# A change to a kernel

A Trainium2 kernel in raw Bass. Each change is traced through the code before it is run; then its result is given, and at the end why.

## The inputs

From the reference program:

~~~python
D_MODEL = 1024
BATCH = 1
SEQ = 1024
DEPTH = 1
D_MIX = D_MODEL
D_CONV = D_MIX // 2
CONV_GROUPS = 8
D_GLA = D_MIX - D_CONV
GLA_HEADS = 4
HEAD_V = D_GLA // GLA_HEADS
HEAD_K = HEAD_V // 2
D_GLA_K = GLA_HEADS * HEAD_K
GATE_RANK = 16
GATE_NORMALIZER = 16.0
CHUNK = 64
D_FF = 2816
CONV_WIDTH = 3
EPS = 1e-6
SPLIT_SIZES = (D_CONV, D_CONV, D_CONV,
               D_GLA_K, D_GLA_K, D_GLA, D_GLA,
               GATE_RANK, GATE_RANK)
D_IN = sum(SPLIT_SIZES)
N_MIXERS = 2
RMS_EPS = 1e-6
MLA_HEADS = 8
QK_NOPE_DIM = 128
QK_ROPE_DIM = 64
V_HEAD_DIM = 128
Q_LORA_RANK = 384
KV_LORA_RANK = 256
ROPE_THETA = 10000.0
Q_BLOCK = 128
MLA_WIDTH = MLA_HEADS * V_HEAD_DIM
MLA_QK_DIM = QK_NOPE_DIM + QK_ROPE_DIM
MLA_IN_WIDTH = Q_LORA_RANK + KV_LORA_RANK + QK_ROPE_DIM + MLA_WIDTH
HYENA_WIDTH = D_MODEL
HYENA_ORDER = 2
SHORT_CONV = 3
POS_EMB_DIM = 33
POS_BANDS = (POS_EMB_DIM - 1) // 2
FILTER_HIDDEN = 64
N_DIRS = 2
DECAY_TARGET = 1e-2
FAST_DECAY_PCT = 0.3
def setup_inputs(seed=0):
    out = dict(first_inputs(seed))
    for name, value in second_inputs(seed + 1).items():
        if name != "x":
            out[name + "_2"] = value
    return out
def setup_inputs(seed=0):
    import zlib
    import numpy as np
    out = dict(_drawn_inputs(seed))
    spreads = {}
    factors = {'gate_bias_fwd': 4.613,
     'gate_bias_bwd': 4.299,
     'l0_norm_2': 8.0,
     'l0_q_norm_2': 8.0,
     'l0_kv_norm_2': 8.0,
     'final_norm_2': 5.9}
    for name, (base, spread) in spreads.items():
        noise = np.random.default_rng([zlib.crc32(name.encode()), seed]).standard_normal(out[name].shape)
        drawn = base * np.exp(spread * noise) if base else spread * noise
        out[name] = jnp.asarray(drawn.astype(out[name].dtype))
    for name, factor in factors.items():
        out[name] = (out[name] * factor).astype(out[name].dtype)
    return out
~~~

## The kernel

This version passes the check below. Parts that the changes do not touch are left out, as marked.

~~~python
from contextlib import ExitStack
import concourse.bass as bass
from concourse import mybir
ACT = mybir.ActivationFunctionType
ALU = mybir.AluOpType
AX = mybir.AxisListType
F32 = mybir.dt.float32
F32R = mybir.dt.float32r
U8 = mybir.dt.uint8
P = 128
T = 1024
HT = 512
D = 1024
KT = D // P
TT = T // P
FF = 2816
FT = FF // P
HEADS = 4
CH = 64
NCH = T // CH
DMA = 16
EPS = 1e-6
MH = 8
ROPE = 64
QR, KVR = 384, 256
QT, KVT = QR // P, KVR // P
CT = QT + KVT
SOFT = (P + ROPE) ** -0.5
RING = 3
STG = 2
U_CONV = 13
U_OUT = 25
U_FF = 33
U_LOOP = U_FF + 4
U_L0 = 99
# ... lines 36 to 42 stand in the diff
E_L0 = E_OUT + KT
E_LAST = E_L0 + 14
GLA_AT = {0: "scores0", 2: "scores1", 4: "keys", 6: "values", 10: "sums", 21: "output", 23: "norm"}
C_PRE, C_POST, C_FPRE, C_FPOST, C_L0, C_FIN = (KT * n for n in range(6))
C_CN = 6 * KT
C_HN = C_CN + CT
C_BIAS = C_HN + 1
C_CA = C_BIAS + HEADS
C_CF = C_CA + 12
C_LOW = C_CF + 6 * FT
NC = C_LOW + 1
LINE_PAD = 88
def block_kernel(nc, xT, w_units, cols, w_gate, cos_t, sin_t, ident_t, mask_t, outT):
    ctx = ExitStack()
    with ctx:
        def sem(name):
            return ctx.enter_context(nc.semaphore(name))
        def sb(name, shape, dt=F32):
            return ctx.enter_context(nc.sbuf_tensor(name, shape, dt))
        def over(*tensors):
            with ExitStack() as s:
                return [s.enter_context(nc.sbuf_tensor(*t)) for t in tensors]
        mix = nc.dram_tensor("mix", (12 * P, T), F32, kind="Internal").ap()
        resid1 = nc.dram_tensor("resid1", (KT, P, T), F32, kind="Internal").ap()
        resid2 = nc.dram_tensor("resid2", (KT, P, T), F32, kind="Internal").ap()
        gates = nc.dram_tensor("gates", (MH, P, T), F32, kind="Internal").ap()
        heads = nc.dram_tensor("heads", (MH, P, T), F32, kind="Internal").ap()
        col = sb("col", [P, NC])
        idn = sb("idn", [P, P])
        ones = sb("ones", [P, P])
        epsc = sb("epsc", [P, 2])
        mask = sb("mask", [P, 2, HT], U8)
        stat = sb("stat", [P, 4, 4])
        dec = sb("dec", [P, 2, NCH])
        sb("to_line", [P, LINE_PAD])
        wstage = sb("wstage", [P, STG, 8, P])
        wh = sb("wh", [P, RING, 8, P], F32R)
        wl = sb("wl", [P, RING, 8, P], F32R)
        rstd = sb("rstd", [P, T])
        root = sb("root", [P, T])
        sq = sb("sq", [P, 2, T])
        xin, = over(("xin", [P, KT, T], F32))
        ko, vt, ki, kq, gc, qi, conv, prod = over(
            ("ko", [P, T], F32), ("vt", [P, T], F32), ("ki", [P, T], F32), ("kq", [P, T], F32),
            ("gc", [P, T], F32), ("qi", [P, T], F32), ("conv", [P, T], F32), ("prod", [P, T], F32))
        yo, = over(("yo", [P, KT, T], F32))
        ch, gspill = over(("ch", [P, CT, T], F32R), ("gspill", [P, 3, T], F32))
        _c, qnh, qnl, qps = over(("pad2", [P, CT, T], F32), ("qnh", [P, 2, HT], F32R),
                                 ("qnl", [P, 2, HT], F32R), ("qps", [P, 2, HT], F32R))
        sb("region1", [P, 8 * T])
        hh, hl = over(("hh", [P, KT, T], F32R), ("hl", [P, KT, T], F32R))
        ybh, ybl = over(("ybh", [P, 4, T], F32R), ("ybl", [P, 4, T], F32R))
        pth, ptl, vh, vl, pp = over(
            ("pth", [P, TT, HT], F32R), ("ptl", [P, TT, HT], F32R), ("vh", [P, TT, 2 * P], F32R),
            ("vl", [P, TT, 2 * P], F32R), ("pp", [P, 4, T], F32))
        y3, res = over(("y3", [P, KT, T], F32), ("res", [P, KT, T], F32))
        sb("region2", [P, 16 * T])
        yah, yal, cum, m01, lr, wg = over(
            ("yah", [P, 4, T], F32R), ("yal", [P, 4, T], F32R), ("cum", [P, HEADS, T], F32),
            ("m01", [P, T], F32), ("lr", [32, T], F32), ("wg", [32, HEADS, P], F32))
        spill, _y, sgo, _z, spv, scf, scb = over(
            ("spill", [P, 3, T], F32), ("pad3", [P, 4, T], F32), ("sgo", [P, T], F32), ("pad4", [P, HEADS, T], F32),
# ... lines 105 to 122 left out
        def in_slot(n):
            return wh[:, n], wl[:, n]
# ... lines 125 to 137 left out
        w_high, w_split, w_act = sem("w_high"), sem("w_split"), sem("w_act")
        unit_done = sem("unit_done")
        col_in, const_in, x_in = sem("col_in"), sem("const_in"), [sem(f"x_in{k}") for k in range(KT)]
        ones_set, m01_set, pad_set = sem("ones_set"), sem("m01_set"), sem("pad_set")
# ... lines 142 to 150 left out
        exp_q, exp_k, to_last, exp_last = sem("exp_q"), sem("exp_k"), sem("to_last"), sem("exp_last")
        qi_ready, ki_ready, to_first = sem("qi_ready"), sem("ki_ready"), sem("to_first")
# ... lines 153 to 156 left out
        oroot, o_norm, yb_hi, yb_lo = sem("oroot"), sem("o_norm"), sem("yb_hi"), sem("yb_lo")
# ... lines 158 to 203 left out
        def _(sync):
# ... lines 205 to 215 left out
            before, main = (U_OUT + RING) // STG, (NU - STG) // STG
# ... lines 217 to 232 left out
            def load_go(h):
                sync.wait_ge(spilled[2], (h + 1) * DMA)
                if h == HEADS - 1:
                    sync.wait_ge(qi_ready, HEADS)
                else:
                    sync.wait_ge(o_norm, 3 * h)
                sync.dma_start((kq if h == HEADS - 1 else sgo)[:, :],
                               mix[(3 * h + 2) * P:(3 * h + 3) * P, :]).then_inc(g_in[h == HEADS - 1], DMA)
            for u in range(STG, U_CONV):
# ... lines 242 to 244 left out
            load_unit(U_CONV)
            load_q(0)
            for u in range(U_CONV + 1, U_CONV + 4):
                load_unit(u)
            for h in range(HEADS):
                if h + 1 < HEADS:
# ... lines 251 to 255 left out
                load_unit(U_CONV + 3 * h + 4)
                load_unit(U_CONV + 3 * h + 5)
                if h + 1 < HEADS:
                    load_q(h + 1)
                load_unit(U_CONV + 3 * h + 6)
                if h + 1 < HEADS:
                    load_v(h + 1)
            load_unit(U_OUT + 4)
# ... lines 264 to 273 left out
            first, second = (U_FF + 3) // STG, (U_L0 + 3) // STG
            with sync.Fori(before, first) as i:
                pairs_of_loads(i)
            residual(1, xT, resid1, U_FF + 5)
            load(U_FF + 6, (U_FF + 6) % STG, U_FF + 6 - STG + 1)
# ... lines 279 to 286 left out
                sync.wait_ge(fin_half, k + 1)
                sync.dma_start(outT[k, :, 0:HT], y3[:, k, 0:HT]).then_inc(out_half, DMA)
            sync.wait_ge(out_half, KT * DMA)
        @block.gpsimd
        def _(pool):
            pool.memset(ones[:, :], 1.0)
            pool.memset(epsc[:, 1:2], EPS * CH)
            pool.memset(epsc[:, 0:1], EPS).then_inc(ones_set, 1)
            pool.memset(m01[:, :], 1.0).then_inc(m01_set, 1)
            pool.wait_ge(m01_set, 1)
            chunks = m01[:, :].rearrange("p (n c) -> p n c", c=CH)
            pool.memset(chunks[0:CH, :, 0:1], 0.0).then_inc(m01_set, 1)
            pool.wait_ge(m01_set, 2)
            pool.memset(chunks[CH:P, :, CH - 1:CH], 0.0).then_inc(m01_set, 1)
            pool.wait_ge(m01_set, 3)
            def split(s, place, loaded, used, highs):
                high, low = place
                pool.wait_ge(w_loaded[s], loaded)
                if used is not None:
                    pool.wait_ge(unit_done, used)
                pool.tensor_tensor(high, wstage[:, s], ones[:, :].unsqueeze(1).to_broadcast([P, 8, P]),
                                   ALU.mult).then_inc(w_high, 1)
                pool.wait_ge(w_high, highs)
                pool.tensor_tensor(low, wstage[:, s], high.bitcast(F32), ALU.subtract).then_inc(w_split, 1)
            def low_part(u, place):
                high, low = place
                pool.wait_ge(w_act, BY_ACT.index(u) + 1)
                pool.tensor_tensor(low, wstage[:, u % STG], high.bitcast(F32), ALU.subtract).then_inc(w_split, 1)
            def split_into(u, place, used):
                split(u % STG, place, DMA * (u // STG + 1), used, u + 1 - sum(v < u for v in BY_ACT))
            def split_one(u, shift=0):
                split_into(u, in_slot((u + shift) % RING), u - RING + 1 if u >= RING else None)
            def split_six(i, shift=0, by_act=0):
                for j in range(6):
                    split(j % STG, in_slot((j + shift) % RING), i * (3 * DMA) + DMA * (j // STG + 1),
                          i * 6 + (j - RING + 1), i * 6 + (j + 1 - by_act))
            def key_differences(h):
                c3 = cum[:, h, :].rearrange("p (n c) -> p n c", c=CH)
                ko3 = ko[:, :].rearrange("p (n c) -> p n c", c=CH)
                pool.wait_ge(cum_ready, 2 * h + 2)
                if h:
                    pool.wait_ge(kv_done, h)
                for rows, last, signal in ((slice(0, CH), CH - 1, to_first), (slice(CH, P), 0, to_last)):
                    pool.tensor_tensor(ko3[rows], c3[rows, :, last:last + 1].to_broadcast([CH, NCH, CH]),
                                       c3[rows], ALU.subtract).then_inc(signal, 1)
                    pool.wait_ge(to_first, h + 1)
            def keys_out(h):
                pool.wait_ge(k_in, 2 * DMA * (h + 1))
                pool.wait_ge(exp_last, h + 1)
                pool.tensor_tensor(ko[:, :], kq[:, :], ko[:, :], ALU.mult).then_inc(kout_ready, 1)
            def keys_in(h):
                pool.wait_ge(k_in, 2 * DMA * (h + 1))
                pool.wait_ge(exp_k, h + 1)
                pool.tensor_tensor(ki[:, :], kq[:, :], ki[:, :], ALU.mult).then_inc(ki_ready, 1)
            def queries(h):
                pool.wait_ge(q_in, 2 * DMA * (h + 1))
                pool.wait_ge(exp_q, h + 1)
                pool.tensor_tensor(qi[:, :], kq[:, :], qi[:, :], ALU.mult).then_inc(qi_ready, 1)
# ... lines 345 to 355 stand in the diff
                if h + 1 < HEADS:
                    keys_in(h + 1)
                split_one(U_CONV + 3 * h + 3)
                if h + 1 < HEADS:
                    key_differences(h + 1)
                    keys_out(h + 1)
                split_one(U_CONV + 3 * h + 4)
                if h + 1 < HEADS:
                    queries(h + 1)
            split_one(U_OUT + 2)
            for h in range(HEADS - 1):
# ... lines 367 to 373 stand in the diff
            split_into(U_FF + 1, EXTRA[0], U_OUT + 1)
            split_into(U_FF + 2, in_slot(1), U_FF - 1)
            pool.wait_ge(h_lo, 2 * KT)
            low_part(U_FF + 3, in_slot(2))
            pool.wait_ge(h_lo, 3 * KT)
# ... lines 379 to 385 stand in the diff
                low_part(U_L0 + 1 + j, EXTRA[j])
            for m in range(KT - 1):
                pool.wait_ge(fsq_ready, KT + m + 1)
                if m:
                    pool.wait_ge(acc_step2, m)
                    pool.tensor_tensor(root[:, HT:T], root[:, HT:T], sq[:, m % 2, HT:T], ALU.add).then_inc(acc_step2, 1)
                else:
                    pool.tensor_tensor(root[:, HT:T].rearrange("p (a b) -> p a b", b=P),
                                       sq[:, 0, HT:T].rearrange("p (a b) -> p a b", b=P),
                                       ones[:, :].unsqueeze(1).to_broadcast([P, HT // P, P]),
                                       ALU.mult).then_inc(acc_step2, 1)
            for u in range(U_L0 + 3, U_L0 + 5):
                pool.wait_ge(h_lo, (u - U_L0 + 1) * KT)
                low_part(u, in_slot(u % RING))
# ... lines 400 to 406 stand in the diff
            for k in range(KT):
                pool.wait_ge(y_scaled, k + 1)
                pool.tensor_tensor(y3[:, k, 0:HT], y3[:, k, 0:HT], rstd[:, 0:HT], ALU.mult).then_inc(fin_half, 1)
        @block.tensor
        def _(pe):
            SPLIT = ((wh, 0), (wh, 1), (wl, 0))
            def products(out, wslot, b, x, xk, start, stop):
                for n, (w, part) in enumerate(SPLIT):
                    for half in range(2):
                        t = slice(half * HT, half * HT + HT)
                        mm = pe.matmul(out[:, t], w[:, wslot, b, :], x[part][:, xk, t],
                                       start=start and n == 0, stop=stop and n == 2)
                return mm
            def unit(out, wslot, x):
                for k in range(KT):
                    mm = products(out, wslot, k, x, k, k == 0, k == KT - 1)
                mm.then_inc(unit_done, 1)
            def first_units(wslots):
                for k in range(KT):
                    pe.wait_ge(h_lo, k + 1)
                    for j, wslot in enumerate(wslots):
                        mm = products(slot(j), wslot, k, (hh, hl), k, k == 0, k == KT - 1)
                        if k == KT - 1:
                            mm.then_inc(unit_done, 1)
                pe.wait_ge(sq_used, KT - 1)
                sums(slot(3), root[:, :]).then_inc(norm_sum, 1)
            def half_products(out, parts, k, half, start, stop):
                t = slice(half * HT, half * HT + HT)
                for m, (w, part) in enumerate(((0, 0), (0, 1), (1, 0))):
                    mm = pe.matmul(out, parts[w][:, k, :], (hh, hl)[part][:, k, t], start=start and m == 0,
                                   stop=stop and m == 2)
                return mm
            def units_by_halves(n, base, places, free):
                for half in range(2):
                    t = slice(half * HT, half * HT + HT)
                    for k in range(KT):
                        pe.wait_ge(h_lo, KT + halves_before(n, half) + k + 1)
                        for j in range(3):
                            if half == 0 and k == 0:
                                pe.wait_ge(w_split, base + j + 1)
                                if j == 2:
                                    pe.wait_ge(*free)
                            mm = half_products(bank(2 * j + half), places[j], k, half, k == 0, k == KT - 1)
                            if half and k == KT - 1:
                                mm.then_inc(unit_done, 1)
                    pe.wait_ge(sq_used, KT - 1 + (2 * n - 1 + half) * (KT - 2))
                    pe.matmul(bank(6 + half), ones[:, :], root[:, t], start=True, stop=False)
                    pe.wait_ge(sq_ready, KT + halves_before(n, half) + KT)
                    pe.matmul(bank(6 + half), ones[:, :], sq[:, (KT - 1) % 2, t], start=False,
                              stop=True).then_inc(norm_sum, 1)
                pe.wait_ge(w_split, base + 4)
                for half in range(2):
                    pe.wait_ge(root_ready, 2 * n + half)
                    for k in range(KT):
                        mm = half_products(bank(6 + half), places[3], k, half, k == 0, k == KT - 1)
                mm.then_inc(unit_done, 1)
            def sums(out, x, start=True, stop=True):
# ... lines 464 to 467 left out
            def sum_half(half, n, summed, squared):
                t = slice(half * HT, half * HT + HT)
                pe.wait_ge(*summed)
                pe.matmul(bank(n), ones[:, :], root[:, t], start=True, stop=False)
# ... lines 472 to 487 left out
            for u in range(2, U_CONV):
# ... lines 489 to 491 left out
                unit(slot(u % 3), u % RING, H)
# ... lines 493 to 514 left out
            def gla_scores(h, s):
                if s == 0:
                    pe.wait_ge(qi_ready, h + 1)
                    pe.wait_ge(ki_ready, h + 1)
                    pe.wait_ge(*((osq_ready, h) if h else (evac, U_CONV - 1)))
                else:
                    pe.wait_ge(*((oroot, h) if h else (gate_evac, HEADS)))
# ... lines 522 to 556 left out
            for c in range(12):
                for k in range(KT):
# ... lines 559 to 561 left out
                    if k == 0:
                        pe.wait_ge(w_split, U_CONV + c + 1)
                        pe.wait_ge(evac, E_CONV + c - 1 if c else E_CONV - 2)
                    mm = products(slot((c + 1) % 2), (U_CONV + c) % RING, k, H, k, k == 0, k == KT - 1)
                mm.then_inc(unit_done, 1)
            Y = [((yah, yal), k) for k in range(4)] + [((ybh, ybl), k) for k in range(4)]
            def out_unit(m, ks=range(KT)):
                if ks[0] == 0:
                    pe.wait_ge(w_split, m + (U_OUT + 1))
                    pe.wait_ge(*((osq_ready, HEADS) if m == 1 else (evac, E_OUT - 1 if m == 0 else E_OUT + max(m - 2, 0))))
                for k in ks:
# ... lines 573 to 577 left out
                    mm = products(slot((m + 1) % 3), (U_OUT + m) % RING, k, x, xk, k == 0, k == KT - 1)
# ... lines 579 to 585 left out
            pe.wait_ge(w_split, U_FF)
            pe.wait_ge(evac, E_OUT + KT - 3)
            for half in range(2):
                t = slice(half * HT, half * HT + HT)
                for k, (x, xk) in enumerate(Y):
                    if half and k == KT // 2:
                        sum_half(0, 6, (acc_step, KT - 1), (half_tile, 1))
                    for n, (w, part) in enumerate(SPLIT):
                        mm = pe.matmul(bank(4 + half), w[:, (U_FF - 1) % RING, k, :], x[part][:, xk, t],
# ... lines 595 to 597 left out
            units_by_halves(1, U_FF, (in_slot(0), EXTRA[0], in_slot(1), in_slot(2)), (evac, E_L0))
            def down(base, buf, groups, wslot=(U_LOOP + 6) % RING):
                pe.wait_ge(w_split, base + 2)
                pe.wait_ge(a_lo, groups * 2 + 2)
                for m in range(KT):
                    if not isinstance(groups, int) or groups or m >= 2:
                        pe.wait_ge(down_evac, groups * KT + (m - 1))
                    for kk in range(2):
                        mm = products(slot(2 + m % 2), (wslot + kk) % RING, m, (ah, al), 2 * buf + kk,
# ... lines 607 to 611 left out
            def ff_group(i, d, first):
                base = i * 12 + (U_LOOP + 6 * d)
                for j in range(4):
                    pe.wait_ge(w_split, base + (j + 1))
                    pe.wait_ge(up_evac, j + 1 if first and j < 2 else i * 8 + (4 * (1 + d) + j - 1))
                    unit(slot(j % 2), (U_LOOP + 2 + j) % RING, H)
# ... lines 618 to 623 left out
            def last_down(half, m, kks):
                t = slice(half * HT, half * HT + HT)
                for kk in kks:
                    for n, (w, part) in enumerate(SPLIT):
                        mm = pe.matmul(bank(4 + m % 4), w[:, (U_LOOP + 62 + kk) % RING, m, :],
                                       (ah, al)[part][:, kk, t], start=kk == 0 and n == 0, stop=kk == 1 and n == 2)
                return mm
            pe.wait_ge(w_split, U_L0 - 1)
# ... lines 632 to 635 left out
            pe.wait_ge(w_split, U_L0)
# ... lines 637 to 650 left out
            units_by_halves(2, U_L0, (in_slot(2), EXTRA[0], EXTRA[1], in_slot(0)), (down_evac, 12 * KT))
            for j in range(4, len(L0_SLOTS)):
                pe.wait_ge(w_split, U_L0 + j + 1)
                pe.wait_ge(evac, E_L0 + 1 + max(n for n in range(j) if L0_SLOTS[n] == L0_SLOTS[j]))
                unit(slot(L0_SLOTS[j]), j % RING, H)
                if j in (8, 9):
# ... lines 657 to 661 left out
                    sums(slot(3), (acc, root)[j - 8][:, :]).then_inc(csum_done, 1)
# ... lines 663 to 672 left out
            def piece(number, kind, bk, out_before, pair, par):
# ... lines 674 to 680 left out
                if kind[0] == "K":
                    mm = project(bank(bk), u % RING, 2 * QT, (QT, QT + 1), half)
                elif kind[0] == "N":
                    mm = project(bank(bk), u % RING, 0, range(QT), half)
                elif kind[0] == "R":
                    mm = project(bank(bk), u % RING, QT, range(QT), half)
                else:
                    for n in range(2):
                        tok = slice((2 * half + n) * P, (2 * half + n + 1) * P)
                        for k in range(KVT):
                            for m, (x, w) in enumerate(((ch, wh), (cl, wh), (ch, wl))):
                                mm = pe.matmul(bank(bk)[:, 2 * P * n:2 * P * n + 2 * P], x[:, QT + k, tok],
                                               w[:, u % RING, 2 * k:2 * k + 2, :],
# ... lines 694 to 751 left out
            def last_products(m, k, halves=(0, 1)):
                for n in range(3):
                    w, part = SPLIT[n]
                    for half in halves:
                        t = slice(half * HT, half * HT + HT)
                        mm = pe.matmul(slot(m % 3)[:, t], w[:, (U_LAST + m) % RING, k, :], head_parts(k)[part][:, t],
# ... lines 758 to 797 left out
        def _(act):
# ... lines 799 to 804 left out
            def high_and_square(src, gain, k, t, used):
# ... lines 806 to 808 left out
                act.activation(sq[:, k % 2, t] if k else root[:, t], src, ACT.Square).then_inc(sq_ready, 1)
            def weight_high(u, place, used):
                act.wait_ge(w_loaded[u % STG], DMA * (u // STG + 1))
                act.wait_ge(unit_done, used)
                act.activation(place[0], wstage[:, u % STG], ACT.Copy).then_inc(w_act, 1)
            def take_root(out, src, count, eps, signal):
                act.activation(out, src, ACT.Sqrt, bias=epsc[:, eps:eps + 1], scale=1.0 / count).then_inc(signal, 1)
            def half_roots(half, n, count):
                act.wait_ge(half_sum, count)
                take_root(root[:, half * HT:half * HT + HT], bank(n), D, 0, half_root)
# ... lines 819 to 824 left out
            take_root(root[:, :], slot(3), D, 0, root_ready)
            def gate_logs(g):
# ... lines 827 to 832 left out
                act.activation(root[:, :], z, ACT.Abs).then_inc(gate_fn, 1)
                act.wait_ge(gate_fn, 3 * g + 1)
                act.activation(root[:, :], root[:, :], ACT.Exp, scale=-1.0).then_inc(gate_fn, 1)
                act.wait_ge(gate_fn, 3 * g + 2)
                act.activation(root[:, :], root[:, :], ACT.Ln, bias=1.0).then_inc(gate_fn, 1)
            def decay_last(h):
# ... lines 839 to 844 left out
                act.wait_ge(to_last, h + 1)
# ... lines 846 to 854 left out
            for u in range(1, U_CONV):
# ... lines 856 to 863 left out
                if u == U_CONV - 3:
# ... lines 865 to 869 left out
                act.activation(conv[:, :], prod[:, :], ACT.Copy,
                               scale=col[:, C_CA + 3 * j + 1:C_CA + 3 * j + 2]).then_inc(conv_mid, 1)
            def conv_high(j):
                act.wait_ge(conv_sum, j * 3 + 3)
                act.activation(yah[:, j, :], conv[:, :], ACT.Copy).then_inc(ya_hi, 1)
            def turned_kv(h):
                act.wait_ge(kt_done, h + 1)
                act.activation(kot[:, :], slot(2), ACT.Copy).then_inc(kot_ready, 1)
                act.wait_ge(vt_done, h + 1)
                act.activation(vv[:, :], slot(3), ACT.Copy).then_inc(vv_ready, 1)
            def head_root(h):
                act.wait_ge(osum_done, h + 1)
                if h:
                    act.wait_ge(o_norm, 3 * h - 1)
                take_root(root[:, :], slot(3), P, 1, oroot)
            def head_output(h):
                act.wait_ge(o_done, h + 1)
                act.activation(cum[:, h, :], slot(2), ACT.Copy)
                if h:
                    act.wait_ge(osum_done, h)
                act.activation(sq[:, 0, :], slot(2), ACT.Square).then_inc(osq_ready, 1)
            def output_high(h):
                act.wait_ge(o_norm, 3 * h + 3)
                act.activation(ybh[:, h, :], cum[:, h, :], ACT.Copy).then_inc(yb_hi, 1)
            for h in range(HEADS):
                if h:
                    head_root(h - 1)
                if h + 1 < HEADS:
                    decay_k(h + 1)
                if h == 1:
                    for s in spilled:
                        act.wait_ge(s, 4 * DMA)
                if h:
                    conv_high(h - 1)
                turned_kv(h)
                if h + 1 < HEADS:
                    decay_last(h + 1)
                centre_tap(h)
                if h + 1 < HEADS:
                    decay_q(h + 1)
                head_output(h)
            head_root(HEADS - 1)
            act.wait_ge(unit_done, U_OUT)
            output_high(0)
            conv_high(HEADS - 1)
            for h in range(1, HEADS):
                output_high(h)
            def first_residuals(source):
                for half in range(2):
                    t = slice(half * HT, half * HT + HT)
                    for k in range(2):
                        act.dma_start(xr[:, k, t], source[k, :, t]).then_inc(xr_in[k][half], DMA)
            first_residuals(xT)
            def out_tile(m, b):
                act.wait_ge(unit_done, m + (U_OUT + 1))
                act.activation(yo[:, m, :], slot((b + 1) % 3), ACT.Copy)
                if not isinstance(m, int) or m >= 2:
# ... lines 927 to 932 stand in the diff
                t = slice(half * HT, half * HT + HT)
                act.wait_ge(*((unit_done, U_FF) if half else (half_done, 1)))
                act.activation(yo[:, KT - 1, t], bank(4 + half), ACT.Copy)
                if half == 0:
                    act.wait_ge(acc_step, KT - 2)
                act.activation(sq[:, 1, t], bank(4 + half), ACT.Square).then_inc(evac if half else half_tile, 1)
                half_roots(half, 6 + half, half + 1)
            weight_high(U_FF + 3, in_slot(2), U_FF)
            def residual(n, gain):
                def norm_root(half):
                    act.wait_ge(norm_sum, 2 * n + half)
                    take_root(root[:, half * HT:half * HT + HT], bank(6 + half), D, 0, root_ready)
                for half in range(2):
                    t = slice(half * HT, half * HT + HT)
                    for k in range(KT):
                        act.wait_ge(res_ready, halves_before(n, half) + k + 1)
                        high_and_square(yo[:, k, t], gain, k, t, KT - 1 + (2 * n - 2 + half) * (KT - 2))
                        if half and k == 1:
                            norm_root(0)
                if n == 1:
                    weight_high(U_FF + 4, in_slot(0), U_FF + 1)
                norm_root(1)
                if n == 1:
                    weight_high(U_FF + 5, in_slot(1), U_FF + 3)
            residual(1, C_FPRE)
            act.wait_ge(h_lo, 3 * KT)
            act.wait_ge(res_out, 2 * KT * DMA)
            for k in range(KT):
                act.activation(yo[:, k, :].rearrange("p (a b) -> p a b", b=P),
                               ones[:, :].unsqueeze(1).to_broadcast([P, KT, P]), ACT.Copy,
                               scale=0.0).then_inc(yo_zero, 1)
            def ff_pair(p, b):
                act.wait_ge(tap_sum, p * 6 + 3)
                act.activation(cc[:, 0, :], cc[:, 0, :], ACT.Silu).then_inc(act_silu, 1)
                act.wait_ge(a_mul, p + 1)
                act.activation(ah[:, b, :], cc[:, 1, :], ACT.Copy).then_inc(a_hi, 1)
            weight_high(U_FF + 6, in_slot(2), U_FF + 4)
            ff_pair(0, 0)
            weight_high(U_FF + 7, in_slot(0), U_FF + 5)
            ff_pair(1, 1)
            weight_high(U_FF + 8, in_slot(1), U_FF + 6)
            def ff_group(i, d, first):
                for j in range(2):
                    if not first:
                        act.wait_ge(unit_done, i * 12 + (U_LOOP + 6 * d - 6 + 0))
                    ff_pair(i * 4 + (2 * (1 + d) + j), 2 * ((1 + d) % 2) + j)
            ff_group(0, 0, True)
            ff_group(0, 1, False)
            with act.Fori(1, 5) as i:
                ff_group(i, 0, False)
                ff_group(i, 1, False)
            act.wait_ge(res_out, 2 * KT * DMA)
            first_residuals(resid1)
            act.wait_ge(a_lo, 22)
            for j in range(2):
                weight_high(U_L0 + 1 + j, EXTRA[j], U_L0 - 2)
            for half in range(2):
# ... lines 990 to 999 left out
            for u in range(U_L0 + 3, U_L0 + 5):
                weight_high(u, in_slot(u % RING), U_L0)
# ... lines 1002 to 1005 left out
            act.activation(kph[:, :], root[:, :], ACT.Copy).then_inc(kp_hi, 1)
# ... lines 1007 to 1018 left out
            for n in range(2):
                act.wait_ge(csum_done, n + 1)
                take_root((acc, root)[n][:, :], slot(3), (QR, KVR)[n], 0, c_root)
# ... lines 1022 to 1075 left out
            def store_head(pair, par, g):
                act.wait_ge(og_ready, pair * 4 + (2 * par + g + 1))
                act.dma_start(heads[pair * 2 + par, :, g * HT:g * HT + HT], root[:, g * HT:g * HT + HT])\
# ... lines 1079 to 1131 left out
            for g in range(2):
                t = slice(g * HT, g * HT + HT)
                act.wait_ge(og_ready, 2 * MH - 1 + g)
                act.activation(head_parts(7)[0][:, t], root[:, t], ACT.Copy).then_inc(oh_ready, 1)
# ... lines 1136 to 1158 left out
        def _(dve):
            f32 = lambda ap: ap.bitcast(F32)
            def inverse(n):
                dve.wait_ge(root_ready, n)
                dve.reciprocal(rstd[:, :], root[:, :]).then_inc(rstd_ready, 1)
                dve.wait_ge(rstd_ready, n)
            def half_inverse(half, count):
                dve.wait_ge(half_root, count)
                t = slice(half * HT, half * HT + HT)
                dve.reciprocal(rstd[:, t], root[:, t]).then_inc(half_rstd, 1)
# ... lines 1169 to 1174 left out
            for k in range(KT):
                low_of(xin[:, k, :], C_PRE, k, slice(0, T), k + 1)
                if k:
                    dve.wait_ge(sq_ready, k + 1)
                    dve.tensor_tensor(root[:, :], root[:, :], sq[:, k % 2, :], ALU.add).then_inc(sq_used, 1)
# ... lines 1180 to 1192 left out
            def summed_logs(g):
                z = sq[:, g % 2, :]
                dve.wait_ge(gate_fn, 3 * g + 3)
                dve.scalar_tensor_tensor(z, z, 0.0, root[:, :], ALU.min, ALU.subtract).then_inc(la_ready, 1)
# ... lines 1197 to 1202 left out
            for u in range(1, U_CONV):
                i, j = (u - 1) // 3, (u - 1) % 3
                dve.wait_ge(unit_done, u + 1)
                if i:
                    dve.wait_ge(spilled[j], i * DMA)
                scaled(spill[:, j, :], slot(u % 3), evac)
                if u in (3, 5, 7, 9):
                    biased(u // 2 - 1)
                if u in (4, 6, 8, 10):
                    summed_logs(u // 2 - 2)
            dve.wait_ge(cum_ready, 2 * HEADS)
            dve.memset(scf[:, :], 0.0)
            dve.memset(scb[:, :], 0.0)
            dve.memset(spv[0:CH, 0, :], 0.0)
            dve.memset(spv[CH:P, NCH - 1, :], 0.0).then_inc(pad_set, 1)
            dve.wait_ge(pad_set, 1)
            def gated_input(j):
                dve.wait_ge(unit_done, j * 3 + (U_CONV + 1))
                scaled(gc[:, :], slot(1 - j % 2), evac)
            def convolved(j):
                tap = lambda n: col[:, C_CA + 3 * j + n:C_CA + 3 * j + n + 1]
                dve.wait_ge(unit_done, j * 3 + (U_CONV + 2))
                scaled(prod[:, :], slot(j % 2), evac)
                dve.wait_ge(evac, E_CONV + 3 * j + 2)
                dve.tensor_tensor(prod[:, :], prod[:, :], gc[:, :], ALU.mult).then_inc(prod_ready, 1)
                dve.wait_ge(prod_ready, j + 1)
                dve.wait_ge(conv_mid, j + 1)
                dve.scalar_tensor_tensor(conv[:, 1:T], prod[:, 0:T - 1], tap(0), conv[:, 1:T], ALU.mult,
                                         ALU.add).then_inc(conv_sum, 1)
                dve.wait_ge(conv_sum, j * 3 + 1)
                dve.scalar_tensor_tensor(conv[:, 0:T - 1], prod[:, 1:T], tap(2), conv[:, 0:T - 1], ALU.mult,
                                         ALU.add).then_inc(conv_sum, 1)
            def gated_conv(j):
                dve.wait_ge(unit_done, j * 3 + (U_CONV + 3))
                scaled(gc[:, :], slot(1 - j % 2), evac)
                dve.wait_ge(evac, E_CONV + 3 * j + 3)
                dve.wait_ge(conv_sum, j * 3 + 2)
                dve.tensor_tensor(conv[:, :], conv[:, :], gc[:, :], ALU.mult).then_inc(conv_sum, 1)
            def conv_low(j):
                dve.wait_ge(ya_hi, j + 1)
                dve.tensor_tensor(yal[:, j, :], conv[:, :], f32(yah[:, j, :]), ALU.subtract).then_inc(ya_lo, 1)
            def masked(h, s):
                dve.wait_ge(sc_done, 2 * h + s + 1)
                if h or s:
                    dve.wait_ge(sc_ready, 2 * h + s)
                dve.copy_predicated(scf[:, :], mask[:, 0, :], bank(4 + 2 * s))
                dve.copy_predicated(scb[:, :], mask[:, 1, :], bank(5 + 2 * s)).then_inc(sc_masked, 1)
                dve.wait_ge(sc_masked, 2 * h + s + 1)
                dve.tensor_tensor(sc[:, s * HT:(s + 1) * HT], scf[:, :], scb[:, :], ALU.add).then_inc(sc_ready, 1)
            def states(h):
                dve.wait_ge(kv_done, h + 1)
                if h:
                    dve.wait_ge(o_done, h)
                for n in range(NCH - 1):
                    for way, rows, c, to in ((0, slice(0, CH), n, n + 1),
                                             (1, slice(CH, P), NCH - 1 - n, NCH - 2 - n)):
                        if n:
                            dve.wait_ge(state_step, 30 * h + 2 * (n - 1) + way + 1)
# ... lines 1261 to 1270 stand in the diff
                dve.wait_ge(*((g_in[1], DMA) if h == HEADS - 1 else (g_in[0], DMA * (h + 1))))
                dve.scalar_tensor_tensor(out, out, col[:, C_HN:C_HN + 1], go, ALU.mult,
                                         ALU.mult).then_inc(o_norm, 1)
            for h in range(HEADS):
                masked(h, 0)
                masked(h, 1)
# ... lines 1277 to 1288 stand in the diff
                              ALU.subtract).then_inc(yb_last, 1)
            def add_squares(out, src, m, signal, count):
                if m == 0:
                    dve.tensor_copy(out, src).then_inc(signal, 1)
                else:
                    dve.wait_ge(signal, count)
                    dve.tensor_tensor(out, out, src, ALU.add).then_inc(signal, 1)
            for m in range(KT - 1):
                dve.wait_ge(evac, E_OUT + 1 + m)
                add_squares(root[:, :], sq[:, m % 2, :], m, acc_step, m)
            def residual(n, post, gain):
                for half in range(2):
                    t = slice(half * HT, half * HT + HT)
                    before = halves_before(n, half)
                    low = lambda k: low_of(yo[:, k, t], gain, k, t, KT + before + k + 1)
                    if half or n == 1:
                        half_inverse(half, 2 * n - 1 + half)
                    dve.wait_ge(half_rstd, 2 * n - 1 + half)
                    for k in range(KT):
                        dve.scalar_tensor_tensor(yo[:, k, t], yo[:, k, t], col[:, post + k:post + k + 1],
                                                 rstd[:, t], ALU.mult, ALU.mult).then_inc(res_scaled, 1)
                        if k:
                            low(k - 1)
                        dve.wait_ge(res_scaled, before + k + 1)
                        dve.wait_ge(xr_in[k % 2][half], DMA * (4 * (n - 1) + k // 2 + 1))
                        dve.tensor_tensor(yo[:, k, t], yo[:, k, t], xr[:, k % 2, t], ALU.add).then_inc(res_ready, 1)
                        if k > 1:
                            used = KT - 1 + (2 * n - 2 + half) * (KT - 2) + k - 2
                            dve.wait_ge(sq_ready, KT + before + k)
                            dve.wait_ge(sq_used, used)
                            dve.tensor_tensor(root[:, t], root[:, t], sq[:, (k - 1) % 2, t], ALU.add).then_inc(sq_used, 1)
                    low(KT - 1)
                for half in range(2):
                    t = slice(half * HT, half * HT + HT)
                    dve.wait_ge(root_ready, 2 * n + half)
                    dve.reciprocal(rstd[:, t], root[:, t]).then_inc(rstd_ready, 1)
                dve.wait_ge(rstd_ready, 2 * n + 1)
            residual(1, C_POST, C_FPRE)
            def ff_pair(p, b, base, between, first=0, together=False, begun=False):
                tap = lambda s, n: col[:, bass.ds(p * 6 + (C_CF + 3 * s + n), 1)]
                def projected(s):
                    dve.wait_ge(unit_done, base + (s + 1))
                    scaled(uu[:, s, :], slot(first + s), up_evac)
                for s in range(2):
                    for now in ((0, 1) if s == 0 else ()) if together else () if begun and s == 0 else (s,):
                        projected(now)
                    dve.wait_ge(up_evac, p * 2 + (s + 1))
                    dve.tensor_scalar(cc[:, s, :], uu[:, s, :], tap(s, 1), None, ALU.mult).then_inc(tap_sum, 1)
                    if s:
                        between(0)
                    for n in (0, 2):
                        dve.wait_ge(tap_sum, p * 6 + (3 * s + n // 2 + 1))
                        to, of = (slice(1, T), slice(0, T - 1)) if n == 0 else (slice(0, T - 1), slice(1, T))
                        dve.scalar_tensor_tensor(cc[:, s, to], uu[:, s, of], tap(s, n), cc[:, s, to], ALU.mult,
                                                 ALU.add).then_inc(tap_sum, 1)
                between(1)
                dve.wait_ge(tap_sum, p * 6 + 6)
                dve.wait_ge(act_silu, p + 1)
# ... lines 1347 to 1354 left out
            ff_pair(0, 0, U_FF, nothing, 0, True)
            ff_pair(1, 1, U_FF + 2, lambda m: third_up() if m == 1 else None, 2)
# ... lines 1357 to 1375 left out
            def last_squares(m):
                dve.wait_ge(fsq_ready, m + 1)
                if m:
                    dve.wait_ge(acc_step, KT - 1 + m)
                    dve.tensor_tensor(root[:, 0:HT], root[:, 0:HT], sq[:, m % 2, 0:HT], ALU.add).then_inc(acc_step, 1)
                else:
                    dve.tensor_copy(root[:, 0:HT], sq[:, 0, 0:HT]).then_inc(acc_step, 1)
            for c in range(2 * KT):
# ... lines 1384 to 1387 left out
                else:
                    dve.wait_ge(unit_done, U_L0)
# ... lines 1390 to 1402 left out
            dve.wait_ge(unit_done, U_L0 + 1)
            scaled(acc[:, :], slot(0), evac)
            dve.wait_ge(evac, E_L0 + 1)
            rotate(acc[:, :], cost[:, :], sint[:, :], root[:, :], sq[:, 0, :], rope_part, 1, kp_sum, qp_part)
            dve.wait_ge(kp_hi, 1)
            dve.tensor_tensor(kpl[:, :], root[:, :], f32(kph[:, :]), ALU.subtract).then_inc(kp_lo, 1)
            dve.wait_ge(kp_lo, 1)
            for n in range(CT):
                dve.wait_ge(unit_done, U_L0 + n + 2)
                scaled(cq[:, n, :], slot(L0_SLOTS[1 + n]), evac)
                dve.wait_ge(csq_ready, n + 1)
                total = (acc if n < QT else root)[:, :]
# ... lines 1415 to 1419 left out
            def gate_tile(m):
                dve.wait_ge(unit_done, U_L0 + 7 + m)
# ... lines 1422 to 1427 left out
            for n in range(2):
                dve.wait_ge(c_root, n + 1)
                inv = (acc, root)[n][:, :]
                dve.reciprocal(inv, inv).then_inc(c_rstd, 1)
# ... lines 1432 to 1480 left out
            def inverse_sum(pair, par, n):
                c = pair * 16 + (8 * par + n)
                dve.wait_ge(s_exp, c + 1)
                dve.reciprocal(stat[:, n % 4, 3:4], stat[:, n % 4, 2:3]).then_inc(s_inv, 1)
# ... lines 1485 to 1488 left out
            def gated(pair, par, g):
# ... lines 1490 to 1493 left out
                dve.tensor_tensor(root[:, t], bank(6), rstd[:, t], ALU.mult).then_inc(og_ready, 1)
# ... lines 1495 to 1526 left out
            for g in range(2):
# ... lines 1528 to 1530 left out
                low(head_parts(7)[1][:, t], root[:, t], head_parts(7)[0][:, t], MH + g, oh_ready, ol_ready)
            for m in range(KT - 1):
# ... lines 1533 to 1536 left out
                add_squares(root[:, :], sq[:, m % 2, :], m, facc_step, m)
# ... lines 1538 to 1594 left out
def _columns(np, inputs):
# ... lines 1596 to 1600 left out
    parts.append(np.stack([np.concatenate([b[CH * h:CH * h + CH] for b in (bf, bb)]) for h in range(HEADS)], 1))
# ... lines 1602 to 1605 left out
def _gate_weights(np, inputs):
    w = np.zeros((32, HEADS, P), inputs["gate_up_fwd"].dtype)
    w[0:16, :, 0:CH] = inputs["gate_up_fwd"][0].reshape(16, HEADS, CH)
    w[16:32, :, CH:P] = inputs["gate_up_bwd"][0].reshape(16, HEADS, CH)
# ... lines 1610 to 1615 left out
    same = i[:, None] // CH == i[None, :] // CH
# ... lines 1617 to 1641 left out
~~~

## The check

Each version is built for the chip and then run in the instruction-level simulator with its race detector on. The run must end, and the outputs must be finite and agree with the reference within bounds. A version can fail by a data race, a semaphore race, a deadlock, NaN or inf, wrong values, a read of memory that it has not written, or a refusal by the build. The simulator fills memory that was never written with NaN and refuses most reads of bytes that still belong to an earlier tile. The race detector takes semaphore waits and drains, with what follows from them, as order. Queue order serves between TensorE's matmuls and transposes, except in the row-tile case below; on another engine it does not order a compute instruction's write after an earlier compute instruction's read, whatever the distance. It also counts as data races, when nothing orders them, two engines on one PSUM bank and 32-partition quadrant, reads included; two matmuls from different row tiles of one tiling mode into one bank and quadrant; and two Pool instructions in which different Q7 cores both read or both write the same 16 partitions, the cores being counted from each operand's start partition. A wait on an engine's compute instruction covers its earlier compute instructions. Most reads of SBUF or PSUM bytes last written under another tensor's name are refused, padding included.

## Change 1, to the kernel above

~~~diff
--- before.py
+++ after.py
@@ -36,7 +36,7 @@
 U_ATT = 113
 U_LAST = 125
 NU = 133
-BY_ACT = (*range(U_FF + 3, U_FF + 9), *range(U_L0 + 1, U_L0 + 5))
+BY_ACT = (U_OUT + 3, *range(U_FF + 3, U_FF + 9), *range(U_L0 + 1, U_L0 + 5))
 L0_SLOTS = (0, 1, 2, 3, 0, 1, 2, 3, 0, 1, 2, 0, 1, 2)
 E_CONV = U_CONV
 E_OUT = U_OUT
@@ -345,11 +345,11 @@
             for u in range(U_CONV - 1):
                 split_one(u)
             key_differences(0)
+            split_one(U_CONV - 1)
             keys_out(0)
             keys_in(0)
-            split_one(U_CONV - 1)
+            split_one(U_CONV)
             queries(0)
-            split_one(U_CONV)
             split_one(U_CONV + 1)
             for h in range(HEADS):
                 split_one(U_CONV + 3 * h + 2)
@@ -367,7 +367,8 @@
                 pool.wait_ge(yb_hi, h + 1)
                 pool.tensor_tensor(ybl[:, h, :], cum[:, h, :], ybh[:, h, :].bitcast(F32),
                                    ALU.subtract).then_inc(yb_lo, 1)
-            for u in range(U_OUT + 3, (U_OUT // 6 + 1) * 6):
+            low_part(U_OUT + 3, in_slot((U_OUT + 3) % RING))
+            for u in range(U_OUT + 4, (U_OUT // 6 + 1) * 6):
                 split_one(u)
             for u in range((U_OUT // 6 + 1) * 6, U_FF + 1):
                 split_one(u)
@@ -379,7 +380,7 @@
             for u in range(U_FF + 4, U_FF + 9):
                 low_part(u, in_slot((u + 2) % RING))
             with pool.Fori(U_FF // 6 + 2, U_L0 // 6) as i:
-                split_six(i, 2, 6)
+                split_six(i, 2, 7)
             for u in range(U_L0 // 6 * 6, U_L0 + 1):
                 split_one(u, 2)
             for j in range(2):
@@ -400,7 +401,7 @@
             for u in range(U_L0 + 5, (U_L0 // 6 + 2) * 6):
                 split_one(u)
             with pool.Fori(U_L0 // 6 + 2, NU // 6) as i:
-                split_six(i, 0, 10)
+                split_six(i, 0, 11)
             for u in range(NU // 6 * 6, NU):
                 split_one(u)
             pool.wait_ge(half_rstd, 5)
@@ -927,6 +928,7 @@
                     act.wait_ge(acc_step, m - 1)
                 act.activation(sq[:, b % 2, :], slot((b + 1) % 3), ACT.Square).then_inc(evac, 1)
             act.wait_ge(yb_last, 1)
+            weight_high(U_OUT + 3, in_slot((U_OUT + 3) % RING), U_OUT + 1)
             for m in range(KT - 1):
                 out_tile(m, m)
             for half in range(2):
@@ -1261,10 +1263,11 @@
                         dve.scalar_tensor_tensor(spv[rows, to, :], spv[rows, c, :],
                                                  dec[rows, h % 2, c:c + 1], chunk_kv(c)[rows, :], ALU.mult,
                                                  ALU.add).then_inc(state_step, 1)
+            def head_inverse(h):
+                dve.wait_ge(oroot, h + 1)
+                dve.reciprocal(root[:, :], root[:, :]).then_inc(o_norm, 1)
             def head_norm(h):
                 out, go = cum[:, h, :], (kq if h == HEADS - 1 else sgo)[:, :]
-                dve.wait_ge(oroot, h + 1)
-                dve.reciprocal(root[:, :], root[:, :]).then_inc(o_norm, 1)
                 dve.wait_ge(o_norm, 3 * h + 1)
                 dve.tensor_tensor(out, out, root[:, :], ALU.mult).then_inc(o_norm, 1)
                 dve.wait_ge(o_norm, 3 * h + 2)
@@ -1277,12 +1280,15 @@
                 if h:
                     gated_conv(h - 1)
                     conv_low(h - 1)
-                    head_norm(h - 1)
+                    head_inverse(h - 1)
                 gated_input(h)
                 states(h)
+                if h:
+                    head_norm(h - 1)
                 convolved(h)
             gated_conv(HEADS - 1)
             conv_low(HEADS - 1)
+            head_inverse(HEADS - 1)
             head_norm(HEADS - 1)
             dve.wait_ge(yb_hi, HEADS)
             dve.tensor_tensor(ybl[:, HEADS - 1, :], cum[:, HEADS - 1, :], f32(ybh[:, HEADS - 1, :]),
~~~

### Trace

1. Hunks.
- H1: `BY_ACT` gains U_OUT+3 = 28 at index 0; affects `w_act` and `w_high` counts.
- H2: Pool order becomes key_differences(0), split 12, keys_out(0), keys_in(0), split 13, queries(0), split 14; touches `w_split`, `unit_done`, ko, ki, kq, qi.
- H3: unit 28 on Pool becomes `low_part` into ring slot 28 % 3 = 1; wl[:,1], wstage[:,0].
- H4, H5: `split_six` by_act 6→7 and 10→11; `w_high`.
- H6: ScalarE gains `weight_high(28, in_slot(1), 26)` after the `yb_last` wait; wh[:,1], `w_loaded[0]`, `w_act`.
- H7, H8: the reciprocal of root moves to `head_inverse`; `head_norm(h-1)` moves behind `gated_input(h)` and `states(h)`; root, cum, sgo, spv, `o_norm`.

2. Counts of `w_act` and `w_high`. ScalarE issues weight_high for 28, 36, 37..41, 100, 101, 102, 103. `BY_ACT.index(u) + 1` gives 1, 2, 3..7, 8, 9, 10, 11, the same order. `split_one(27)` waits `w_high` 28; `split_one(29)` waits 30 − 1 = 29; unit 35 waits 35. The first loop trip, i = 7, u = 42, waits 42 + 1 − 7 = 36, the next increment. Unit 99 waits 100 − 7 = 93; unit 104 waits 105 − 11 = 94. The second loop, i = 18, u = 108, waits 109 − 11 = 98, after 107 gave 97. `w_split` still rises once per unit in order. All counts agree.

3. The new `weight_high(28)`. Operands: wstage[:,0] in, F32R wh[:,1] out, both SBUF, a ScalarE Copy. It waits `w_loaded[0]` ≥ 16·15 and `unit_done` ≥ 26. Slot 1 was last read by unit 25, whose end is count 26, so the overwrite is ordered. Can 26 arrive while ScalarE stands there? Unit 25 (`out_unit`, m = 0) needs `w_split` 26, `evac` 24 from VectorE, and ybl; ybl comes from `yb_hi`, posted before the `yb_last` wait. `out_tile(0)` already waits `unit_done` 26 on the next line. The load of unit 28 is `load_unit(U_CONV + 3*3 + 6)` and needs the split of 26, which Pool runs inside the head loop. No cycle. Pool's `low_part(28)` waits `w_act` 1, which carries `unit_done` 26, so wl[:,1] is free; the restaging of wstage[:,0] follows `w_split` 29. The `out_tile` calls that follow on ScalarE write yo and sq only.

4. H2, deadlock? `split_one(12)` waits `unit_done` 10 and `split_one(13)` waits 11, both from the first TensorE units, which need nothing from keys_out or queries. On SP the printed order is loads 2..12, `load_unit(13)`, `load_q(0)`. The q load follows load 13 on the same queue; split 13 only needs load 13, which needs split 11. The key load is in lines left out. TensorE unit 12 needs `w_split` 13, now earlier. The order of keys_out, keys_in and queries among themselves is unchanged, and the splits touch only wstage, wh, wl. Closed.

5. root after the split. VectorE: `head_inverse(h-1)` waits `oroot` h, writes root, and raises `o_norm` to 3(h−1)+1. `head_norm(h-1)` waits that value, multiplies (3h−1), then applies the gate (3h). Values run 1, 2, 3 at trip 1, then 4, 5, 6, then 7, 8, 9, and 10, 11, 12 at the tail. ScalarE's `head_root(h)` waits `o_norm` ≥ 3h − 1 before it rewrites root, which is the multiply's completion. `gated_input` and `states` between them touch gc, slots, spv, dec, not root. `output_high(h)` waits 3h+3. Ordered.

6. Deadlock through `states(h)` now preceding `head_norm(h-1)`? `states(h)` waits `kv_done` h+1 and `o_done` h. What waits on `o_norm` of head h−1: `head_root(h)`, `load_go(h)` for h below 3, and at the tail `output_high(h-1)`.
- ScalarE order: trip h holds turned_kv(h), centre_tap(h), head_output(h); `head_root(h)` opens trip h+1. `kv_done` h+1 needs only turned_kv(h), which is ahead of that wait.
- SP: `load_go(h)` for h below 3 waits `o_norm` 3h and blocks later loads. Its position is in lines 251 to 255, left out, at the head of a trip before `load_unit(13+3h+4)`.
- If it stands in trip h, it holds units 3h+17 onward, with q(h+1) and v(h+1). `gated_input(h)` needs `unit_done` 3h+14, unit 3h+13, loaded in trip h−1 or before. By `GLA_AT` (keys at 4, values at 6, sums at 10, output at 21, norm at 23 of 24 steps per head), `kv_done` h+1 is posted at step 10, during unit 3h+14, also loaded earlier; v(h) was loaded in trip h−1. So `states(h)` can finish and `head_norm(h-1)` runs.
- `head_norm(h-1)` itself needs `g_in`, from `load_go(h-1)`, which needs head_norm(h−2) from the previous trip.
No cycle in the printed lines.

7. TensorE's needs from VectorE. Unit c waits `evac` E_CONV + c − 1; the order of `evac` increments (gated_conv, gated_input, convolved) is unchanged. `gla_scores` waits `osq_ready` and `oroot`, not `o_norm`. The output step of head h needs `states(h)`, now earlier. `convolved(h)` comes after `head_norm(h-1)` as before, so `conv_mid` and `prod_ready` keep their relation.

8. Aliasing in the region holding cum and spv. One overlay is yah (4T), yal (4T), cum (4T), m01, lr, wg. The other is spill (3T), pad3 (4T), sgo (T, offset 7T), pad4 (4T over cum), spv at 12T, then scf, scb. So sgo lies on yal[:,3], and spv lies on m01 and onward. `head_norm` touches cum[:,h−1] and sgo; `states` touches spv. They are disjoint, so the swap adds no overlap. yal[:,3] is written by `conv_low(3)` at the tail. Is that write ordered after the last read of sgo, in `head_norm(2)`?
- Before: head_norm(2), gated_input(3), states(3), convolved(3), gated_conv(3), conv_low(3).
- After: head_norm(2), convolved(3), gated_conv(3), conv_low(3).
- Queue order does not serve. But `convolved(3)` has `dve.wait_ge(evac, E_CONV + 3*j + 2)` on its own `scaled` instruction, issued after head_norm(2), and a wait on an engine's compute instruction covers its earlier compute instructions. Closed.

9. What relied on head_norm(h−1) preceding `states(h)` or `gated_input(h)`? `o_done` h+1 and `state_step` used to imply head_norm(h−1) complete. The reload of sgo is guarded directly by `o_norm` 3h. cum[:,h−1] is next read under `o_norm` and `yb_hi`. cum[:,h−1] was written by head_output(h−1), covered through `oroot` h, a later ScalarE instruction. kq as gate is read only at the tail by head_norm(3), after `g_in[1]`. sq[:,0] is not touched by head_norm. At the tail, `add_squares` rewrites root after the `yb_hi` HEADS wait, which carries `o_norm` 12. `g_in[0]` values 16, 32, 48 stay separated, since each load waits for the prior norm's third increment.

10. Weighing. Counts agree, the ScalarE copy into wh[:,1] is closed by `act.wait_ge(unit_done, used)` with used = 26, and root is closed by `act.wait_ge(o_norm, 3 * h - 1)`. The riskiest new access is the later read of sgo in head_norm(2) against the write of yal[:,3], closed by the `evac` wait in `convolved(3)`. The remaining doubt is a wait cycle through `load_go`, whose position and TensorE's head steps are left out; the printed lines give none. The forecast is a pass.

Verdict before the run: it passes the check (chance of passing: 77 in 100).

### Result

The version failed with a data race.

~~~text
RaceCondition: Serialization hazard (Pool instruction with Q7 core 0 reading SBUF partitions 64-79 then Pool instruction with Q7 core 4 reading SBUF partitions 64-79): the earlier instruction is Pool instruction #37 and engine Pool is only synchronized with Pool instructions through #36 when the current instruction issues; two Q7 cores both reading, or both writing, the same 16 SBUF partitions at the same time can corrupt data and hang the Pool engine (seen on trn2 hardware). Make the Pool engine wait for the earlier instruction's completion before it issues the current one.
Earlier instruction:
I-429 :  PL TensorTensor wait:S[to_first]>=1 out=[dt.float32@ko_set+65536:[[1024, 64], [1, 1024]]] in=[dt.float32@cum_set+262144:[[4096, 64], [64, 16], [0, 64]], dt.float32@cum_set+262144:[[4096, 64], [1, 1024]]] op=AluOpType.subtract  update:S[to_last]++1
Current instruction:
I-433 :  PL TensorTensor wait:S[unit_done]>=10 out=[dt.float32r@wh_set:[[3072, 128], [1, 1024]]] in=[dt.float32@wstage_set:[[2048, 128], [1, 1024]], dt.float32@ones_set:[[128, 128], [0, 8], [1, 128]]] op=AluOpType.mult  update:S[w_high]++1
~~~

## Trying a fix

The message pairs Pool #37, I-429, the second subtract of `key_differences(0)`, with I-433, the first multiply of `split_one(12)`. I-429 starts at partition 64, so its core 0 reads 64-79; I-433 starts at 0, so its core 4 reads them. After either subtract Pool waits only `to_first` >= 1, which covers #36; `unit_done` >= 10 does not cover #37. Formerly `keys_out(0)` came next, and its `exp_last` wait followed ScalarE's `to_last` wait. Moving `split_one(U_CONV - 1)` between them, in H2, exposed the gap. The repair must wait for #37's completion: each subtract raises its `signal` once per head, so waiting `signal` >= h + 1 does this and keeps the move. The later heads use the same function and get the same wait.

~~~diff
--- before.py
+++ after.py
@@ -330,5 +330,5 @@
                     pool.tensor_tensor(ko3[rows], c3[rows, :, last:last + 1].to_broadcast([CH, NCH, CH]),
                                        c3[rows], ALU.subtract).then_inc(signal, 1)
-                    pool.wait_ge(to_first, h + 1)
+                    pool.wait_ge(signal, h + 1)
             def keys_out(h):
                 pool.wait_ge(k_in, 2 * DMA * (h + 1))
~~~

The first turn still waits `to_first`; the second now waits `to_last` >= h + 1, raised by the subtract just issued, so the wait needs no other engine and cannot close a cycle. No count or buffer changes. The other printed Pool operations on part of the partitions, the `m01` memsets, already have waits behind them. The remaining risk is a second fault in the moved `head_norm` or in left-out lines, hidden by this early stop. Chance of passing: 87 in 100.

The patched version passed the check.

The pass confirms that the missing wait behind the `to_last` subtract was this version's only fault under the check; the patched version was not run on a chip. The patch cures the fault and keeps every hunk. It gives up only the overlap of that subtract with the next Pool instruction. For heads 1 to 3 the wait is likely redundant, since `keys_out` waits on `exp_last`. The try states as fact "its `exp_last` wait followed ScalarE's `to_last` wait"; the increment of `exp_last` is in left-out lines, so this is a guess.

## Why change 1 failed

The deciding rule comes from the check. Cores are counted from each operand's start partition, so two Pool instructions can meet on the same partitions through different cores although their tensors differ. In the passing kernel the `exp_last` wait in `keys_out(0)` stood between them and likely carried the completion of the `to_last` subtract.

The message says that the clash can corrupt data and hang the Pool engine, as seen on trn2. The Trainium skill, "GPSIMD Engine Reference", agrees that consecutive Pool instructions are no barrier between cores.

The trace in hindsight. Step 4 went wrong: "The order of keys_out, keys_in and queries among themselves is unchanged, and the splits touch only wstage, wh, wl. Closed." It tested the reordering for deadlock and for shared tensors only, as if Pool instructions on different tensors could not conflict. It also omitted that the splits read `ones`.

No step looked at the new neighbours `key_differences(0)` and `split_one(U_CONV - 1)`. The printed loop shows a second trip that starts at partition 64 and a wait that names `to_first` on both trips, so the check's Q7 rule applied to the next full-width Pool instruction.

Step 10 therefore named the wrong riskiest access. The counts in steps 2, 3, 5 and 8 recount correctly.

To carry over. When Pool instructions are reordered, compare each one with every earlier one whose completion Pool has not yet waited for, whichever of the two starts at the higher partition. Where both read, or both write, the same 16 partitions through different Q7 cores, counted from each operand's start partition, the later one must wait, directly or through another engine, for the earlier one's completion. Sharing no tensor does not clear the pair under this check.
